# A change to a kernel

A Trainium2 kernel in raw Bass. Each change is traced through the code before it is run; then its result is given, and at the end why.

## The inputs

From the reference program:

~~~python
D_MODEL = 2048
BATCH = 1
SEQ = 256
DEPTH = 1
Q_BLOCK = 128
HEAD_WIDTH = 128
MLA_HEADS = (D_MODEL // 2) // HEAD_WIDTH
MLA_NOPE_DIM = 128
MLA_ROPE_DIM = 64
MLA_V_DIM = 128
MLA_QK_DIM = MLA_NOPE_DIM + MLA_ROPE_DIM
MLA_Q_RANK = 768
MLA_KV_RANK = 512
MLA_WIDTH = MLA_HEADS * MLA_V_DIM
FOX_HEADS = (D_MODEL // 2) // HEAD_WIDTH
FOX_HEAD_DIM = HEAD_WIDTH
FOX_WIDTH = FOX_HEADS * FOX_HEAD_DIM
D_MIX = MLA_WIDTH + FOX_WIDTH
ROPE_THETA = 10000.0
NORM_EPS = 1e-6
IN_SPLITS = (MLA_Q_RANK, MLA_KV_RANK, MLA_ROPE_DIM, MLA_WIDTH,
             FOX_WIDTH, FOX_WIDTH, FOX_WIDTH, FOX_HEADS, FOX_WIDTH)
D_IN = (MLA_Q_RANK + MLA_KV_RANK + MLA_ROPE_DIM + MLA_WIDTH
        + 4 * FOX_WIDTH + FOX_HEADS)
HEAD_DIM = 128
HEADS_PER_GROUP = 4
DILATED_GROUPS = ((128, 1), (512, 4), (2048, 16))
N_ATT_GROUPS = 3
N_ATT_HEADS = N_ATT_GROUPS * HEADS_PER_GROUP
ATT_WIDTH = N_ATT_HEADS * HEAD_DIM
ATT_OUT_WIDTH = HEADS_PER_GROUP * HEAD_DIM
ROPE_DIM = HEAD_DIM // 4
def setup_inputs(seed=0):
    out = dict(first_inputs(seed))
    for name, value in second_inputs(seed + 1).items():
        if name != "x":
            out[name + "_2"] = value
    return out
def setup_inputs(seed=0):
    import zlib
    import numpy as np
    out = dict(_drawn_inputs(seed))
    spreads = {}
    factors = {'g_q_latent': 8.0,
     'g_kv_latent': 5.775,
     'g_post': 3.767,
     'ffn1_norm_2': 3.575,
     'mix_norm_2': 2.919,
     'sg_ln_g_2': 6.772,
     'sg_ln_b_2': 30.933,
     'sg_b_2': 4.781,
     'ffn2_norm_2': 4.054,
     'b_forget': 57.032}
    for name, (base, spread) in spreads.items():
        noise = np.random.default_rng([zlib.crc32(name.encode()), seed]).standard_normal(out[name].shape)
        drawn = base * np.exp(spread * noise) if base else spread * noise
        out[name] = __import__('jax').numpy.asarray(drawn.astype(out[name].dtype))
    for name, factor in factors.items():
        out[name] = (out[name] * factor).astype(out[name].dtype)
    return out
~~~

## The kernel

This version passes the check below. Parts that the changes do not touch are left out, as marked.

~~~python
import math
from contextlib import ExitStack
import concourse.bass as bass
from concourse import mybir
F32 = mybir.dt.float32
F32R = mybir.dt.float32r
I32 = mybir.dt.int32
ACT = mybir.ActivationFunctionType
ALU = mybir.AluOpType
AX = mybir.AxisListType
P = 128
D = 2048
SEQ = 256
HALVES = SEQ // P
W = 512
KD = D // P
CHUNKS = D // W
FF = 5632
KF = FF // P
FF_CHUNKS = FF // W
QUAD = 32
QUADS = P // QUAD
TURN = HALVES * W // QUADS
EPS_RMS = 1e-6
EPS_LN = 1e-5
QR, KVR, ROPE, NOPE = 768, 512, 64, 128
HEADS = 8
QK = NOPE + ROPE
FOX = HEADS * P
C_LAT, C_GM = 0, QR + KVR + ROPE
C_FQ = C_GM + HEADS * P
C_FK, C_FV, C_FL = C_FQ + FOX, C_FQ + 2 * FOX, C_FQ + 3 * FOX
C_GF = C_FL + HEADS
LAT = QR + KVR + ROPE + HEADS
LAT2 = LAT - 2 * W
MLA_SCALE = QK ** -0.5
FOX_SCALE = P ** -0.5
MASKED = -1e30
GROUPS_M = 3
PER_GROUP = 4
ATT_W = GROUPS_M * PER_GROUP * P
SG_GROUPS = 12
SG_W = SG_GROUPS * P
DILATIONS = (1, 4, 16)
MIX_ROPE = P // 4
MIX_SCALE = P ** -0.5
W2_QKV, W2_U, W2_VS, W2_GA, W2_GS = 0, 3 * ATT_W, 3 * ATT_W + SG_W, 3 * ATT_W + 2 * SG_W, 3 * ATT_W + 2 * SG_W + D
TILES = 2
RING = 4
AHEAD = 3
G_D = KD // TILES
GAINS = {"pre": 0, "lat": 16, "ffn1": 26, "mix": 42, "ffn2": 58, "sg_b": 74}
GAIN_ROWS = 86
NORMS = ("pre", "q", "kv", "post", "ffn1", "mix", "ln", "ffn2", "final")
FIRST_UNITS = ([("lat", G_D, W), ("lat", G_D, W), ("lat", G_D, LAT2)]
               + [("uq", QR // P // TILES, W)] * 3 + [("ukv", KVR // P // TILES, W)] * 4
               + [("fox", G_D, W)] * 6 + [("gate", G_D, W)] * 4)
FIRST_GROUPS = sum(g for _, g, _ in FIRST_UNITS)
LAT2_FIRST, LAT2_END = 2 * G_D, 3 * G_D
ALL_GROUPS = (FIRST_GROUPS + CHUNKS * G_D + 2 * (FF_CHUNKS * 2 * G_D + CHUNKS * KF // TILES)
# ... lines 61 to 63 left out
MLA_STEPS = [(5 * h + d, step, h) for h in range(HEADS)
             for d, step in ((0, "heads"), (1, "scores"), (3, "probs"), (4, "values"))]
FOX_STEPS = [(48 + 4 * h + d, step, h) for h in range(HEADS)
             for d, step in ((4, "values"), (0, "heads"), (1, "scores"), (3, "probs"))]
MIX_STEPS = [(8 * h + d, step, h, g) for h in range(PER_GROUP)
# ... lines 69 to 71 left out
def two_pi_parts():
    rest, parts = 2 * math.pi, []
    for _ in range(4):
        e = math.floor(math.log2(rest)) - 7
        parts.append(math.floor(rest / 2.0 ** e) * 2.0 ** e)
        rest -= parts[-1]
    return parts + [rest]
def raw_target(group):
    n = 16 * (group // RING + 1)
    if group >= LAT2_FIRST:
        n += 16 * ((min(group, LAT2_END - RING + group % RING) - LAT2_FIRST) // RING + 1)
    return n
class Place:
    def __init__(self):
        self.n = dict(group=0, unit=0, job=0, chunk=0, ready=0, score=0, value=0, turn=0)
        self.turn, self.adds = None, {}
    def target(self, what, more=0, times=1, ring=1):
        v = times * ((self.n[what] + more) // ring)
        if self.turn is not None and self.adds.get(what):
            v = v + self.turn * (times * self.adds[what] // ring)
        return v
    def loop(self, engine, turns, adds):
        with engine.Fori(0, turns) as i:
            before = dict(self.n)
            self.turn, self.adds = i, adds
            yield i
            for k in self.n:
                assert self.n[k] - before[k] == adds.get(k, 0), k
        for k, v in adds.items():
            self.n[k] += v * (turns - 1)
        self.turn, self.adds = None, {}
def build(nc, x, positions, w_in, w_uq, w_ukv, b_forget, w_out, g_post, ffn1_w_gate_2, ffn1_w_up_2,
# ... lines 104 to 106 left out
    with ctx:
        LINE = 2048
        top = (nc.sbuf_base + LINE - 1) // LINE * LINE
        def place_at(name, shape, dt, offset):
            size = int(np_prod(shape[1:])) * 4
            assert offset + size <= nc.sbuf_usable_end, (name, offset + size, nc.sbuf_usable_end)
            return nc.alloc_sbuf_tensor_at(name, shape, dt, offset=offset), (offset + size + 31) // 32 * 32
        xres, top = place_at("xres", [P, HALVES, D], F32, top)
# ... lines 115 to 117 left out
        whi, top = place_at("whi", [P, RING, TILES, W], F32R, top)
        wlo, top = place_at("wlo", [P, RING, TILES, W], F32R, top)
# ... lines 120 to 123 left out
        stats, top = place_at("stats", [P, HALVES, 4, 6], F32, top)
        stats2, top = place_at("stats2", [P, HALVES, 4, 6], F32, top)
        moments, top = place_at("moments", [P, len(NORMS), HALVES, 2], F32, top)
# ... lines 127 to 158 left out
        h_hi, top = place_at("h_hi", [P, KF, SEQ], F32R, region)
        h_lo, top = place_at("h_lo", [P, KF, SEQ], F32R, top)
# ... lines 161 to 165 left out
        gfinal, top = place_at("gfinal", [P, D], F32, top)
# ... lines 167 to 191 left out
        h_dram = nc.dram_tensor("h_dram", (P, QUADS, TURN), F32, kind="Internal").ap()
        acc = [ctx.enter_context(nc.psum_tensor(f"acc{i}", [P, HALVES, W], F32)) for i in range(2)]
        tr = [ctx.enter_context(nc.psum_tensor(f"tr{i}", [P, W], F32)) for i in range(2)]
        s_ps = ctx.enter_context(nc.psum_tensor("s_ps", [P, W], F32))
        o_ps = ctx.enter_context(nc.psum_tensor("o_ps", [P, W], F32))
        def sem(name):
            return ctx.enter_context(nc.semaphore(name))
        raw_in = [sem(f"raw_in{i}") for i in range(RING)]
        hi_ready = sem("hi_ready")
        lo_ready = sem("lo_ready")
        group_used = sem("group_used")
        acc_free = [sem(f"acc_free{i}") for i in range(2)]
        chunk_ready = sem("chunk_ready")
        chunk_split = sem("chunk_split")
        h_left, h_landed = sem("h_left"), sem("h_landed")
        tr_done = sem("tr_done")
        tr_hi = sem("tr_hi")
        tr_free = [sem(f"tr_free{i}") for i in range(2)]
        x_in = [sem(f"x_in{c}") for c in range(CHUNKS)]
        ident_in, fix_in, rows_in, pos_in = sem("ident_in"), sem("fix_in"), sem("rows_in"), sem("pos_in")
        ones_ready, bias_in = sem("ones_ready"), sem("bias_in")
# ... lines 213 to 217 left out
        angle_ready, trig_ready = sem("angle_ready"), sem("trig_ready")
        forget_v, forget_a = sem("forget_v"), sem("forget_a")
        wsp_in, mfix_in, ln_in, gpost_in, gfinal_in = (sem("wsp_in"), sem("mfix_in"), sem("ln_in"),
                                                       sem("gpost_in"), sem("gfinal_in"))
        wsp_ready = sem("wsp_ready")
        final_gained = sem("final_gained")
        ln_centred, ln_done = sem("ln_centred"), sem("ln_done")
        vector_step = sem("vector_step")
        pool_step = sem("pool_step")
        out_ready, out_sent = [sem(f"out_ready{h}") for h in range(HALVES)], sem("out_sent")
        block = ctx.enter_context(nc.Block())
        after_first = FIRST_GROUPS + CHUNKS * G_D
        after_ffn1 = after_first + FF_CHUNKS * 2 * G_D + CHUNKS * KF // TILES
        after_mix_in = after_ffn1 + 15 * G_D
        after_mixer = after_mix_in + CHUNKS * (2 * G_D + 8) + CHUNKS * G_D
        @block.sync
        def _(sp):
            at = Place()
            def load(w, k, col, width=W, extra=None):
                slot = at.n["group"] % RING
                if at.n["group"] >= RING:
                    sp.wait_ge(lo_ready, at.target("group", 1 - RING))
                rows = w[k * TILES * P:(k + 1) * TILES * P, :].rearrange("(t p) n -> p t n", p=P)
                main = width - (HEADS if extra is not None else 0)
                cols = slice(col, col + main) if isinstance(col, int) else bass.ds(col, main)
                sp.dma_start(raw[:, slot, :, 0:main], rows[:, :, cols]).then_inc(raw_in[slot], 16)
                if extra is not None:
                    sp.dma_start(raw[:, slot, :, main:width],
                                 rows[:, :, extra:extra + HEADS]).then_inc(raw_in[slot], 16)
                at.n["group"] += 1
            def unit(w, groups, col, width=W, extra=None):
                for k in range(groups):
                    load(w, k, col, width, extra)
                at.n["unit"] += 1
            def ffn(w_gate, w_up, w_down):
                for i in at.loop(sp, FF_CHUNKS, dict(group=2 * G_D, unit=2)):
                    unit(w_gate, G_D, i * W)
                    unit(w_up, G_D, i * W)
                for c in range(CHUNKS):
                    unit(w_down, KF // TILES, c * W)
# ... lines 258 to 285 left out
            def merge_chunk(col):
                unit(w_in_2, G_D, col + W2_GA)
                unit(w_att_out_2, 2, col)
                unit(w_in_2, G_D, col + W2_GS)
                unit(w_sg_out_2, 6, col)
            merge_chunk(0)
            for i in at.loop(sp, CHUNKS - 1, dict(group=2 * G_D + 8, unit=4)):
                merge_chunk(i * W + W)
            for c in range(CHUNKS):
                unit(w_out_2, G_D, c * W)
            ffn(ffn2_w_gate_2, ffn2_w_up_2, ffn2_w_down_2)
            assert at.n["group"] == ALL_GROUPS
            for c in range(CHUNKS):
                for half in range(HALVES):
                    sp.wait_ge(out_ready[half], c + 1)
                sp.dma_start(out[:, c * W:(c + 1) * W].rearrange("(h p) n -> p h n", p=P),
                             xres[:, :, c * W:(c + 1) * W]).then_inc(out_sent, 16)
            sp.wait_ge(out_sent, 16 * CHUNKS)
        @block.gpsimd
        def _(pool):
            nc.gpsimd.memset(ones[:], 1.0).then_inc(ones_ready, 1)
            nc.gpsimd.memset(ncT[:], 0.0).then_inc(ones_ready, 1)
            pool.dma_start(bfb[:], b_forget[:, :].partition_broadcast(P)).then_inc(bias_in, 16)
            pool.wait_ge(values_done, HEADS)
            pool.dma_start(gpost[:], g_post[:, :].partition_broadcast(P)).then_inc(gpost_in, 16)
            blocks = h_dram.rearrange("(a j) q r -> q j a r", a=QUADS)
            def exchange_h_chunks(ready, done):
                for i in range(FF_CHUNKS):
                    pool.wait_ge(chunk_ready, ready + i + 1)
                    pool.dma_start(h_dram, h_turned[:]).then_inc(h_left, 16)
                    pool.wait_ge(h_left, 16 * (done + i + 1))
                    for quad in range(QUADS):
                        pool.dma_start(h_back[quad * QUAD:(quad + 1) * QUAD], blocks[quad]).then_inc(h_landed, 16)
            pool.wait_ge(group_used, after_first)
            exchange_h_chunks(FFN1_READY, 0)
            pool.wait_ge(group_used, after_ffn1)
            pool.dma_start(wsp_raw, sg_w_2.rearrange("g t s -> t g s")).then_inc(wsp_in, 16)
            pool.dma_start(mfix[:], mix_fixed).then_inc(mfix_in, 16)
            pool.dma_start(ln_g, sg_ln_g_2[:, :].partition_broadcast(P)).then_inc(ln_in, 16)
            pool.dma_start(ln_b, sg_ln_b_2[:, :].partition_broadcast(P)).then_inc(ln_in, 16)
            pool.wait_ge(ln_in, 32)
            n = 0
            for c in range(SG_W // W):
                cols = slice(c * W, (c + 1) * W)
                pool.wait_ge(ln_centred, c + 1)
                for half in range(HALVES):
                    nc.gpsimd.tensor_tensor(vs2[:, half, cols], vs2[:, half, cols], ln_g[:, cols],
                                            ALU.mult).then_inc(pool_step, 1)
                    n += 1
                    pool.wait_ge(pool_step, n)
                    nc.gpsimd.tensor_tensor(vs2[:, half, cols], vs2[:, half, cols], ln_b[:, cols],
                                            ALU.add).then_inc(ln_done, 1)
            pool.wait_ge(group_used, after_mixer)
            exchange_h_chunks(FFN2_READY, FF_CHUNKS)
            pool.wait_ge(chunk_split, CHUNKS + FFN2_READY + FF_CHUNKS)
            pool.dma_start(gfinal[:], final_norm_2[:, :].partition_broadcast(P)).then_inc(gfinal_in, 16)
        @block.tensor
        def _(pe):
            at = Place()
            def groups(count, hi, lo, width=W, k0=0):
                if at.n["unit"] >= 2:
                    pe.wait_ge(acc_free[at.n["unit"] % 2], at.target("unit", 0, 2, 2))
                if at.n["chunk"]:
                    pe.wait_ge(chunk_split, at.target("chunk"))
                pair = acc[at.n["unit"] % 2]
                for j in range(count):
                    slot = at.n["group"] % RING
                    first, final = j == 0, j == count - 1
                    def product(left, right, t, half, start=False, stop=False):
                        k = j * TILES + t
                        return nc.tensor.matmul(
                            pair[:, half, 0:width], left[:, k, half * P:(half + 1) * P], right[:, slot, t, 0:width],
                            start=start, stop=stop, skip_group_check=True)
                    pe.wait_ge(hi_ready, at.target("group", 1))
                    for t in range(TILES):
                        for half in range(HALVES):
                            product(hi, whi, t, half, start=first and t == 0)
                    for t in range(TILES):
                        for half in range(HALVES):
                            product(lo, whi, t, half)
                    pe.wait_ge(lo_ready, at.target("group", 1))
                    for t in range(TILES):
                        for half in range(HALVES):
                            last = product(hi, wlo, t, half, stop=final and t == TILES - 1)
                    last.then_inc(group_used, 1)
                    at.n["group"] += 1
                    yield j
                at.n["unit"] += 1
            def job(blocks):
                bank = at.n["job"] % 2
                if at.n["job"] >= 2:
                    pe.wait_ge(tr_free[bank], at.target("job", 0, 1, 2))
                for rows, cols, src in blocks:
                    last = nc.tensor.transpose(tr[bank][0:rows, cols], src, ident[0:src.shape[0], 0:src.shape[0]])
                last.then_inc(tr_done, 1)
                at.n["job"] += 1
            def transpose_chunk(src, col=0, tiles=4, from_input=None):
                if from_input is not None:
                    pe.wait_ge(x_in[from_input], 16)
                else:
                    pe.wait_ge(chunk_ready, at.target("ready", 1))
                    at.n["ready"] += 1
                for b in range(tiles // 2):
                    job([(P, slice(t * SEQ + half * P, t * SEQ + half * P + P),
                          src[:, half, col + (2 * b + t) * P:col + (2 * b + t + 1) * P])
                         for t in range(2) for half in range(HALVES)])
                at.n["chunk"] += 1
            def h_turns():
                at.n["ready"] += 1
                at.n["chunk"] += 1
            def chunk_is_split():
                pe.wait_ge(chunk_split, at.target("chunk"))
            def opening(j, from_input=False):
                if j < CHUNKS:
                    transpose_chunk(xres, j * W, from_input=j if from_input else None)
            def opened(j):
                if j % 2 == 0:
                    later = min(j + 1, CHUNKS) - (j * TILES // 4 + 1)
                    pe.wait_ge(chunk_split, at.n["chunk"] - later)
            def scores(terms_of):
                if at.n["score"]:
                    pe.wait_ge(scores_used, at.n["score"])
                for cols, tok, keys in ((slice(0, 256), slice(P, 2 * P), slice(0, SEQ)),
                                        (slice(256, 384), slice(0, P), slice(0, P))):
                    terms = terms_of(tok, keys)
                    for n, (left, right) in enumerate(terms):
                        last = nc.tensor.matmul(s_ps[:, cols], left, right, start=(n == 0),
                                                stop=(n == len(terms) - 1), skip_group_check=True)
                last.then_inc(scores_done, 1)
                at.n["score"] += 1
            def transposed():
                for back in (1, 2):
                    n = at.n["job"] - back
                    pe.wait_ge(tr_free[n % 2], n // 2 + 1)
            def probs(src):
                job([(P, slice(b * P, (b + 1) * P), src[:, b * P:(b + 1) * P]) for b in range(3)])
            def values(sources):
                transposed()
                if at.n["value"]:
                    pe.wait_ge(values_used, at.n["value"])
                for qb, blocks in ((0, ((2, 0),)), (1, ((0, 0), (1, 1)))):
                    terms = [(pT[:, b * P:(b + 1) * P], v[:, kb, :]) for pT, v in sources for b, kb in blocks]
                    for n, (left, right) in enumerate(terms):
                        last = nc.tensor.matmul(o_ps[:, qb * P:(qb + 1) * P], left, right, start=(n == 0),
                                                stop=(n == len(terms) - 1), skip_group_check=True)
                last.then_inc(values_done, 1)
                at.n["value"] += 1
# ... lines 433 to 553 left out
            def ffn(first_one):
                if first_one:
                    opening(0)
                    opened(0)
                for j in groups(G_D, act_hi, act_lo):
                    if first_one and j + 1 < G_D:
                        opening(j + 1)
                        opened(j + 1)
                    if not first_one and j == 3:
                        transpose_chunk(xres, 3 * W)
                    if not first_one and j == 5:
                        chunk_is_split()
                for j in groups(G_D, act_hi, act_lo):
                    pass
                for i in at.loop(pe, FF_CHUNKS - 1, dict(group=2 * G_D, unit=2, chunk=1, ready=1)):
                    for j in groups(G_D, act_hi, act_lo):
                        if j == 3:
                            h_turns()
                    for j in groups(G_D, act_hi, act_lo):
                        pass
                for c in range(CHUNKS):
                    for j in groups(KF // TILES, h_hi, h_lo):
                        if j == 3:
                            if c == 0:
                                h_turns()
                            elif first_one:
                                transpose_chunk(xres, (c - 1) * W)
                        if c == 0 and j == KF // TILES - 3:
                            chunk_is_split()
            ffn(True)
            for j in groups(G_D, act_hi, act_lo):
# ... lines 585 to 652 left out
        def _(act):
# ... lines 654 to 668 left out
            def groups(count):
                for j in range(count):
                    split_hi(AHEAD)
                    at.n["group"] += 1
                    yield j
                at.n["unit"] += 1
            def unit_ready():
                act.wait_ge(group_used, at.target("group"))
            def pair():
                return acc[at.n["unit"] % 2], acc_free[at.n["unit"] % 2]
# ... lines 679 to 696 left out
            def h_half(tile, half):
                cols = slice(tile, tile + 4) if isinstance(tile, int) else bass.ds(tile, 4)
                return (h_hi[:, cols, half * P:(half + 1) * P].rearrange("p k (a i) -> p k a i", a=QUADS),
                        h_back[:].rearrange("p a (h k i) -> p h k a i", h=HALVES, k=4)[:, half])
            def turned_hi(tile):
                act.wait_ge(h_landed, at.target("turn", 1, 16 * QUADS))
                at.n["turn"] += 1
                for half in range(HALVES):
                    hi, back = h_half(tile, half)
                    nc.scalar.activation(hi, back, ACT.Copy).then_inc(tr_hi, 1)
                at.n["chunk"] += 1
                at.n["ready"] = at.n["chunk"] - CHUNKS
            def opening(j, gain):
                if j < CHUNKS:
                    chunk_hi(act_hi, 4 * j, gain + 4 * j)
            def take_root(norm):
                n = NORMS.index(norm)
                act.wait_ge(ms_ready, n + 1)
                nc.scalar.activation(root[:, n, :], ms[:, n, :], ACT.Sqrt).then_inc(root_ready, 1)
            def load_root_table():
                nc.scalar.activation(spare[:], ms[:, 0, :], ACT.Sqrt)
            def scaled(norm, half):
                n = NORMS.index(norm)
                return rs[:, n, half:half + 1]
            def copy_out(dest, cols, norm, width=W):
                unit_ready()
                a, free = pair()
                nc.scalar.activation(dest[:, 0, cols], a[:, 0, 0:width], ACT.Copy,
                                     scale=scaled(norm, 0)).then_inc(free, 1)
            def activate(dest, func, norm):
                unit_ready()
                a, free = pair()
                for half in range(HALVES):
                    last = nc.scalar.activation(dest[:, half, :], a[:, half, :], func, scale=scaled(norm, half))
                    last.then_inc(free, 1)
            def norm_ready(norm):
                act.wait_ge(rs_ready, NORMS.index(norm) + 1)
            def job_out(dest, src_cols, rows=P):
                bank = at.n["job"] % 2
                act.wait_ge(tr_done, at.n["job"] + 1)
                nc.scalar.activation(dest, tr[bank][0:rows, src_cols], ACT.Copy).then_inc(tr_free[bank], 1)
                at.n["job"] += 1
            def softmax(src_of, scale):
                at.n["value"] += 1
                act.wait_ge(max_ready, at.n["value"])
                for qb in range(2):
                    last = nc.scalar.activation(src_of[qb], src_of[qb], ACT.Exp, bias=soft[:, 1, qb:qb + 1],
                                                scale=scale, accum_out=soft[:, 2, qb:qb + 1])
                last.then_inc(probs_ready, 1)
# ... lines 746 to 849 left out
            def ffn(norm, first_one):
                gain = GAINS[norm]
                if first_one:
                    opening(0, gain)
                for j in groups(G_D):
                    if first_one and j + 1 < G_D:
                        opening(j + 1, gain)
                    if not first_one and j == 3:
                        chunk_hi(act_hi, 12, gain + 12)
                    if j == 6:
                        take_root(norm)
                    if j == 7:
                        norm_ready(norm)
                        activate(g_sb, ACT.Silu, norm)
                for j in groups(G_D):
                    pass
                for i in at.loop(act, FF_CHUNKS - 1, dict(group=2 * G_D, unit=2, chunk=1, ready=1, turn=1)):
                    for j in groups(G_D):
                        if j == 5:
                            turned_hi(i * 4)
                        if j == 7:
                            activate(g_sb, ACT.Silu, norm)
                    for j in groups(G_D):
                        pass
                next_gain = GAINS["mix"]
                for c in range(CHUNKS):
                    for j in groups(KF // TILES):
                        if c == 0 and j == 5:
                            turned_hi(KF - 4)
                        if j == 3:
                            if c and first_one:
                                chunk_hi(act_hi, 4 * (c - 1), next_gain + 4 * (c - 1))
                        if not first_one and c == CHUNKS - 1 and j == KF // TILES - 3:
                            load_root_table()
# ... lines 884 to 905 left out
            for c in range(6):
                for j in groups(G_D):
# ... lines 908 to 921 left out
                    if j == 7:
                        if c == 3:
                            act.wait_ge(wsp_ready, 3)
                        activate((vs2 if c < 3 else u2)[:, :, c % 3 * W:(c % 3 + 1) * W], ACT.Gelu, "mix")
            def merge_chunk(first_one, i=None):
                for j in groups(G_D):
                    if first_one:
# ... lines 929 to 950 left out
                for j in groups(G_D):
                    if j == 3:
                        if c == 0:
                            chunk_hi(merged_hi, 12)
                        else:
                            chunk_hi(act_hi, 4 * (c - 1), GAINS["ffn2"] + 4 * (c - 1))
            ffn("ffn2", False)
            take_root("final")
            norm_ready("final")
            for c in range(CHUNKS):
                act.wait_ge(final_gained, c + 1)
                cols = slice(c * W, (c + 1) * W)
                nc.scalar.activation(xres[:, 0, cols], xres[:, 0, cols], ACT.Copy,
                                     scale=scaled("final", 0)).then_inc(out_ready[0], 1)
        @block.vector
        def _(dve):
            at = Place()
            steps, rotated = [0], [0]
            def settled(instruction):
                steps[0] += 1
                instruction.then_inc(vector_step, 1)
                dve.wait_ge(vector_step, steps[0])
            def split_lo(n):
                m = at.n["group"] + n
                if at.turn is None and m >= ALL_GROUPS:
                    return
                width = LAT2 if LAT2_FIRST <= m < LAT2_END else W
                slot = m % RING
                dve.wait_ge(hi_ready, at.target("group", n + 1))
                nc.vector.tensor_tensor(wlo[:, slot, :, 0:width], raw[:, slot, :, 0:width],
                                        whi[:, slot, :, 0:width].bitcast(F32), ALU.subtract).then_inc(lo_ready, 1)
            def groups(count):
                for j in range(count):
                    split_lo(AHEAD)
                    at.n["group"] += 1
                    yield j
                at.n["unit"] += 1
            def unit_ready():
                dve.wait_ge(group_used, at.target("group"))
            def pair():
                return acc[at.n["unit"] % 2], acc_free[at.n["unit"] % 2]
            def chunk_lo(hi, lo, tile, gain=None, tiles=4):
                for b in range(tiles // 2):
                    bank = at.n["job"] % 2
                    dve.wait_ge(tr_hi, at.target("chunk_job", 1))
                    if gain is None:
                        first = tile + 2 * b
                        cols = slice(first, first + 2) if isinstance(first, int) else bass.ds(first, 2)
                        last = nc.vector.tensor_tensor(
                            lo[:, cols, :], tr[bank][:].rearrange("p (t n) -> p t n", t=2),
                            hi[:, cols, :].bitcast(F32), ALU.subtract)
                    else:
                        for t in range(2):
                            k = 2 * b + t
                            last = nc.vector.scalar_tensor_tensor(
                                lo[:, tile + k, :], tr[bank][:, t * SEQ:(t + 1) * SEQ], gains[:, gain + k:gain + k + 1],
                                hi[:, tile + k, :].bitcast(F32), ALU.mult, ALU.subtract)
                    last.then_inc(tr_free[bank], 1)
                    at.n["job"] += 1
                    at.n["chunk_job"] += 1
                dve.wait_ge(tr_free[bank], at.target("job", -1, 1, 2) + 1)
                dve.sem_inc(chunk_split, 1)
                at.n["chunk"] += 1
                at.n["ready"] = at.n["chunk"] - CHUNKS
            at.n["chunk_job"] = 0
            def turned_lo(tile):
                cols = slice(tile, tile + 4) if isinstance(tile, int) else bass.ds(tile, 4)
                dve.wait_ge(h_landed, at.target("turn", 1, 16 * QUADS))
                at.n["turn"] += 1
                for half in range(HALVES):
                    dve.wait_ge(tr_hi, at.target("chunk_job", 1))
                    at.n["chunk_job"] += 1
                    tok = slice(half * P, (half + 1) * P)
# ... lines 1024 to 1026 left out
                        h_hi[:, cols, tok].bitcast(F32).rearrange("p k (a i) -> p k a i", a=QUADS), ALU.subtract)
                last.then_inc(chunk_split, 1)
                at.n["chunk"] += 1
                at.n["ready"] = at.n["chunk"] - CHUNKS
            def opening(j, gain):
                if j < CHUNKS:
                    chunk_lo(act_hi, act_lo, 4 * j, gain + 4 * j)
            def row_stats(dest, chunk, src, half):
                return nc.vector.bn_stats(dest[:, half, chunk, :], src)
            def mean_square(norm, source, count, eps, centred=False):
                n = NORMS.index(norm)
                for half in range(HALVES):
                    last = nc.vector.bn_aggr(moments[:, n, half, :], source[:, half, 0:count, :])
                settled(last)
                mean, var = moments[:, n, :, 0], moments[:, n, :, 1]
                if centred:
                    nc.vector.tensor_scalar(ms[:, n, :], var, eps, None, ALU.add).then_inc(ms_ready, 1)
                else:
                    settled(nc.vector.tensor_tensor(ms[:, n, :], mean, mean, ALU.mult))
                    nc.vector.scalar_tensor_tensor(ms[:, n, :], ms[:, n, :], eps, var,
                                                   ALU.add, ALU.add).then_inc(ms_ready, 1)
            def row_scale(norm):
                n = NORMS.index(norm)
                dve.wait_ge(root_ready, n + 1)
                nc.vector.reciprocal(rs[:, n, :], root[:, n, :]).then_inc(rs_ready, 1)
            def norm_ready(norm):
                dve.wait_ge(rs_ready, NORMS.index(norm) + 1)
            def scaled(norm, half):
                n = NORMS.index(norm)
                return rs[:, n, half:half + 1]
            def copy_out(dest, cols, norm, width=W):
                unit_ready()
                a, free = pair()
                nc.vector.tensor_scalar(dest[:, 1, cols], a[:, 1, 0:width], scaled(norm, 1), None,
                                        ALU.mult).then_inc(free, 1)
            def unit_out(u):
                dve.wait_ge(acc_free[u % 2], 2 * (u // 2 + 1))
            def job_out(dest, src_cols, rows=P, factor=None):
                bank = at.n["job"] % 2
                dve.wait_ge(tr_done, at.n["job"] + 1)
                if factor is None:
                    last = nc.vector.tensor_copy(dest, tr[bank][0:rows, src_cols])
                else:
                    last = nc.vector.tensor_scalar(dest, tr[bank][0:rows, src_cols], factor, None, ALU.mult)
                last.then_inc(tr_free[bank], 1)
                at.n["job"] += 1
            def rotate(x1, x2, cos, sin, tmp, out1=None, out2=None):
                if rotated[0]:
                    dve.wait_ge(rope_ready, rotated[0])
                rotated[0] += 1
                nc.vector.tensor_tensor(tmp[0], x1, cos, ALU.mult)
                nc.vector.tensor_tensor(tmp[1], x2, sin, ALU.mult)
                nc.vector.tensor_tensor(tmp[2], x2, cos, ALU.mult)
                settled(nc.vector.tensor_tensor(tmp[3], x1, sin, ALU.mult))
                nc.vector.tensor_tensor(x1 if out1 is None else out1, tmp[0], tmp[1], ALU.subtract)
                nc.vector.tensor_tensor(x2 if out2 is None else out2, tmp[2], tmp[3], ALU.add).then_inc(rope_ready, 1)
            def masked_scores(dest, mask, add=None):
                dve.wait_ge(scores_done, at.n["score"] + 1)
                for qb, cols, m in ((1, slice(0, 256), mask), (0, slice(256, 384), mask[:, P:2 * P])):
                    if add is None:
                        last = nc.vector.tensor_tensor(dest[:, cols], s_ps[:, cols], m, ALU.add)
                    else:
                        last = nc.vector.scalar_tensor_tensor(dest[:, cols], s_ps[:, cols], add[qb], m, ALU.add, ALU.add)
                last.then_inc(scores_used, 1)
                at.n["score"] += 1
            def row_max(blocks, axis, scale):
                dve.wait_ge(scores_used, at.n["score"])
                for qb, b in enumerate(blocks):
                    last = nc.vector.tensor_reduce(soft[:, 0, qb:qb + 1], b, axis, ALU.max)
                settled(last)
                nc.vector.tensor_scalar(soft[:, 1, :], soft[:, 0, :], -scale, None, ALU.mult).then_inc(max_ready, 1)
            def values_out(dest, col):
                at.n["value"] += 1
                dve.wait_ge(probs_ready, at.n["value"])
                settled(nc.vector.reciprocal(soft[:, 3, :], soft[:, 2, :]))
                dve.wait_ge(values_done, at.n["value"])
                for qb in range(HALVES):
                    last = nc.vector.tensor_scalar(dest[:, qb, col:col + P], o_ps[:, qb * P:(qb + 1) * P],
                                                   soft[:, 3, qb:qb + 1], None, ALU.mult)
                last.then_inc(values_used, 1)
            def add_residual(c, factor):
                unit_ready()
                a, free = pair()
                cols = slice(c * W, (c + 1) * W)
                nc.vector.scalar_tensor_tensor(xres[:, :, cols], a[:], factor, xres[:, :, cols],
                                               ALU.mult, ALU.add).then_inc(free, 2)
                dve.wait_ge(free, at.target("unit", 0, 2, 2) + 2)
                for half in range(HALVES):
                    last = row_stats(stats, c, xres[:, half, cols], half)
                last.then_inc(chunk_ready, 1)
            at.n["job"] += 1
            dve.wait_ge(tr_free[0], 1)
            opening(0, GAINS["pre"])
            split_lo(0)
            split_lo(1)
            opening(1, GAINS["pre"])
            split_lo(2)
            opening(2, GAINS["pre"])
            def residual_stats(pair_of_chunks):
                for c in (2 * pair_of_chunks, 2 * pair_of_chunks + 1):
                    for half in range(HALVES):
                        last = row_stats(stats, c, xres[:, half, c * W:(c + 1) * W], half)
                settled(last)
# ... lines 1130 to 1283 left out
            def gate_chunk(c):
                u = 16 + c
                unit_out(u)
                dve.wait_ge(values_used, at.n["value"])
                cols = slice(c * W, (c + 1) * W)
                nc.vector.tensor_tensor(o_sb[:, :, cols], o_sb[:, :, cols], gate_tmp, ALU.mult).then_inc(chunk_ready, 1)
# ... lines 1290 to 1304 left out
            def post_gain(c, a, free):
                cols = slice(c * W, (c + 1) * W)
                for half in range(HALVES):
                    nc.vector.tensor_tensor(o_sb[:, half, cols], a[:, half, :], gpost[:, cols],
                                            ALU.mult).then_inc(free, 1)
# ... lines 1310 to 1332 left out
            def post_chunk(c):
                cols = slice(c * W, (c + 1) * W)
                for half in range(HALVES):
                    last = nc.vector.scalar_tensor_tensor(xres[:, half, cols], o_sb[:, half, cols], scaled("post", half),
                                                          xres[:, half, cols], ALU.mult, ALU.add)
                last.then_inc(chunk_ready, 1)
            def final_gain(c):
                cols = slice(c * W, (c + 1) * W)
                for half in range(HALVES):
                    last = nc.vector.tensor_tensor(xres[:, half, cols], xres[:, half, cols], gfinal[:, cols], ALU.mult)
                last.then_inc(final_gained, 1)
            def ffn(norm, first_one):
# ... lines 1345 to 1365 left out
                def gated():
                    norm_ready(norm)
                    unit_ready()
                    dve.wait_ge(acc_free[(at.n["unit"] - 1) % 2], at.target("unit", -1, 2, 2) + 2)
                    a, free = pair()
                    for half in range(HALVES):
                        last = nc.vector.scalar_tensor_tensor(h_sb[:, half, :], a[:, half, :], scaled(norm, half),
                                                              g_sb[:, half, :], ALU.mult, ALU.mult)
                        last.then_inc(free, 1)
                    dve.wait_ge(free, at.target("unit", 0, 2, 2) + 2)
                    nc.vector.transpose(h_turned[:].rearrange("p q (m i) -> p m q i", i=QUAD),
                                        h_sb[:].rearrange("p h (k q j) -> p (h k) q j", q=QUADS, j=QUAD)
                                        ).then_inc(chunk_ready, 1)
                for j in groups(G_D):
                    if j == 7:
# ... lines 1381 to 1388 left out
                next_gain = GAINS["mix"]
                for c in range(CHUNKS):
                    for j in groups(KF // TILES):
                        if c == 0 and j == 5:
                            turned_lo(KF - 4)
                        if j == 3:
                            if c and first_one:
                                chunk_lo(act_hi, act_lo, 4 * (c - 1), next_gain + 4 * (c - 1))
                        if j == KF // TILES - 1:
                            add_residual(c, 0.5)
                            if not first_one:
                                if c == 0:
                                    dve.wait_ge(gfinal_in, 16)
                                dve.wait_ge(chunk_ready, at.n["ready"] + c + 1)
                                if c == CHUNKS - 1:
                                    mean_square("final", stats, 4, EPS_RMS)
                                else:
                                    final_gain(c)
            ffn("ffn1", True)
            for j in groups(G_D):
                if j == 3:
                    chunk_lo(act_hi, act_lo, 12, GAINS["mix"] + 12)
                if j == 6:
                    mean_square("mix", stats, 4, EPS_RMS)
                    row_scale("mix")
                if j == 7:
# ... lines 1415 to 1505 left out
            def merge_chunk(first_one, i=None):
# ... lines 1507 to 1516 left out
                for j in groups(2):
                    if first_one and j == 0:
                        chunk_lo(sg_hi, sg_lo, 8)
                    if j == 1:
                        unit_ready()
                        dve.wait_ge(acc_free[(at.n["unit"] - 1) % 2], at.target("unit", -1, 2, 2) + 2)
                        a, free = pair()
                        nc.vector.tensor_tensor(mixed[:, :, :], a[:], sig_a, ALU.mult).then_inc(free, 2)
                for j in groups(G_D):
                    pass
                for j in groups(6):
                    if j == 5:
                        unit_ready()
                        dve.wait_ge(acc_free[(at.n["unit"] - 1) % 2], at.target("unit", -1, 2, 2) + 2)
                        dve.wait_ge(acc_free[at.n["unit"] % 2], at.target("unit", -2, 2, 2) + 2)
                        a, free = pair()
                        nc.vector.tensor_tensor(sig_g, a[:], sig_g, ALU.mult).then_inc(free, 2)
                        dve.wait_ge(free, at.target("unit", 0, 2, 2) + 2)
                        nc.vector.tensor_tensor(mixed, mixed, sig_g, ALU.add).then_inc(chunk_ready, 1)
            merge_chunk(True)
            for i in at.loop(dve, CHUNKS - 1, dict(group=2 * G_D + 8, unit=4, job=2, chunk=1, chunk_job=2, ready=1)):
# ... lines 1538 to 1541 left out
                        if c == 0:
                            chunk_lo(merged_hi, merged_lo, 12)
                        else:
                            chunk_lo(act_hi, act_lo, 4 * (c - 1), GAINS["ffn2"] + 4 * (c - 1))
                    if j == 7:
                        add_residual(c, 1.0)
            ffn("ffn2", False)
            row_scale("final")
            norm_ready("final")
            for c in range(CHUNKS):
                cols = slice(c * W, (c + 1) * W)
                if c == 1:
                    final_gain(CHUNKS - 1)
                dve.wait_ge(final_gained, c + 1)
                nc.vector.tensor_scalar(xres[:, 1, cols], xres[:, 1, cols], scaled("final", 1), None,
                                        ALU.mult).then_inc(out_ready[1], 1)
def np_prod(shape):
    n = 1
    for s in shape:
        n *= s
    return n
_INS = ["x", "positions", "w_in", "w_uq", "w_ukv", "b_forget", "w_out", "g_post", "ffn1_w_gate_2", "ffn1_w_up_2",
        "ffn1_w_down_2", "w_in_2", "sg_ln_g_2", "sg_ln_b_2", "sg_w_2", "w_att_out_2", "w_sg_out_2", "w_out_2",
        "ffn2_w_gate_2", "ffn2_w_up_2", "ffn2_w_down_2", "final_norm_2"]
_DROP = {"x", "w_in", "w_uq", "w_ukv", "w_out", "ffn1_w_gate_2", "ffn1_w_up_2", "ffn1_w_down_2", "w_in_2", "sg_w_2",
         "w_att_out_2", "w_sg_out_2", "w_out_2", "ffn2_w_gate_2", "ffn2_w_up_2", "ffn2_w_down_2"}
_BY_ROW = ["g_pre", "g_q_latent", "g_kv_latent", "ffn1_norm_2", "mix_norm_2", "ffn2_norm_2", "sg_b_2"]
# ... lines 1569 to 1580 left out
        before = (s >= t) if d == 1 else ((t - s) % d == 0)
# ... lines 1582 to 1589 left out
def kernel(**inputs):
# ... lines 1591 to 1604 left out
    for name, a in arrays.items():
        args.append(nc.dram_tensor(name, a.shape, mybir.dt.from_np(a.dtype), kind="ExternalInput").ap())
    args.append(nc.dram_tensor("out", (SEQ, D), F32, kind="ExternalOutput").ap())
# ... lines 1608 to 1611 left out
~~~

## The check

Each version is built for the chip and then run in the instruction-level simulator with its race detector on. The run must end, and the outputs must be finite and agree with the reference within bounds. A version can fail by a data race, a semaphore race, a deadlock, NaN or inf, wrong values, a read of memory that it has not written, or a refusal by the build. The simulator fills memory that was never written with NaN and refuses most reads of bytes that still belong to an earlier tile. The race detector takes semaphore waits and drains, with what follows from them, as order. Queue order serves between TensorE's matmuls and transposes, except in the row-tile case below; on another engine it does not order a compute instruction's write after an earlier compute instruction's read, whatever the distance. It also counts as data races, when nothing orders them, two engines on one PSUM bank and 32-partition quadrant, reads included; two matmuls from different row tiles of one tiling mode into one bank and quadrant; and two Pool instructions in which different Q7 cores both read or both write the same 16 partitions, the cores being counted from each operand's start partition. A wait on an engine's compute instruction covers its earlier compute instructions. Most reads of SBUF or PSUM bytes last written under another tensor's name are refused, padding included.

## Change 1, to the kernel above

~~~diff
--- before.py
+++ after.py
@@ -200,6 +200,7 @@
         hi_ready = sem("hi_ready")
         lo_ready = sem("lo_ready")
         group_used = sem("group_used")
+        half_used = sem("half_used")
         acc_free = [sem(f"acc_free{i}") for i in range(2)]
         chunk_ready = sem("chunk_ready")
         chunk_split = sem("chunk_split")
@@ -296,11 +297,11 @@
             ffn(ffn2_w_gate_2, ffn2_w_up_2, ffn2_w_down_2)
             assert at.n["group"] == ALL_GROUPS
             for c in range(CHUNKS):
-                for half in range(HALVES):
+                for half in reversed(range(HALVES)):
                     sp.wait_ge(out_ready[half], c + 1)
-                sp.dma_start(out[:, c * W:(c + 1) * W].rearrange("(h p) n -> p h n", p=P),
-                             xres[:, :, c * W:(c + 1) * W]).then_inc(out_sent, 16)
-            sp.wait_ge(out_sent, 16 * CHUNKS)
+                    sp.dma_start(out[half * P:(half + 1) * P, c * W:(c + 1) * W],
+                                 xres[:, half, c * W:(c + 1) * W]).then_inc(out_sent, 16)
+            sp.wait_ge(out_sent, 16 * CHUNKS * HALVES)
         @block.gpsimd
         def _(pool):
             nc.gpsimd.memset(ones[:], 1.0).then_inc(ones_ready, 1)
@@ -342,7 +343,7 @@
         @block.tensor
         def _(pe):
             at = Place()
-            def groups(count, hi, lo, width=W, k0=0):
+            def groups(count, hi, lo, width=W, k0=0, ends_by_half=False):
                 if at.n["unit"] >= 2:
                     pe.wait_ge(acc_free[at.n["unit"] % 2], at.target("unit", 0, 2, 2))
                 if at.n["chunk"]:
@@ -357,6 +358,19 @@
                             pair[:, half, 0:width], left[:, k, half * P:(half + 1) * P], right[:, slot, t, 0:width],
                             start=start, stop=stop, skip_group_check=True)
                     pe.wait_ge(hi_ready, at.target("group", 1))
+                    if ends_by_half and final:
+                        pe.wait_ge(lo_ready, at.target("group", 1))
+                        for half in range(HALVES):
+                            for t in range(TILES):
+                                product(hi, whi, t, half)
+                            for t in range(TILES):
+                                product(lo, whi, t, half)
+                            for t in range(TILES):
+                                last = product(hi, wlo, t, half, stop=t == TILES - 1)
+                            last.then_inc((half_used, group_used)[half], 1)
+                        at.n["group"] += 1
+                        yield j
+                        continue
                     for t in range(TILES):
                         for half in range(HALVES):
                             product(hi, whi, t, half, start=first and t == 0)
@@ -572,7 +586,7 @@
                     for j in groups(G_D, act_hi, act_lo):
                         pass
                 for c in range(CHUNKS):
-                    for j in groups(KF // TILES, h_hi, h_lo):
+                    for j in groups(KF // TILES, h_hi, h_lo, ends_by_half=not first_one and c == CHUNKS - 1):
                         if j == 3:
                             if c == 0:
                                 h_turns()
@@ -957,8 +971,8 @@
             ffn("ffn2", False)
             take_root("final")
             norm_ready("final")
-            for c in range(CHUNKS):
-                act.wait_ge(final_gained, c + 1)
+            act.wait_ge(final_gained, CHUNKS - 1)
+            for c in range(CHUNKS - 1):
                 cols = slice(c * W, (c + 1) * W)
                 nc.scalar.activation(xres[:, 0, cols], xres[:, 0, cols], ACT.Copy,
                                      scale=scaled("final", 0)).then_inc(out_ready[0], 1)
@@ -1033,10 +1047,12 @@
                     chunk_lo(act_hi, act_lo, 4 * j, gain + 4 * j)
             def row_stats(dest, chunk, src, half):
                 return nc.vector.bn_stats(dest[:, half, chunk, :], src)
-            def mean_square(norm, source, count, eps, centred=False):
+            def aggregate(norm, source, count, half):
+                return nc.vector.bn_aggr(moments[:, NORMS.index(norm), half, :], source[:, half, 0:count, :])
+            def mean_square(norm, source, count, eps, centred=False, aggregated=0):
                 n = NORMS.index(norm)
-                for half in range(HALVES):
-                    last = nc.vector.bn_aggr(moments[:, n, half, :], source[:, half, 0:count, :])
+                for half in range(aggregated, HALVES):
+                    last = aggregate(norm, source, count, half)
                 settled(last)
                 mean, var = moments[:, n, :, 0], moments[:, n, :, 1]
                 if centred:
@@ -1114,6 +1130,19 @@
                 for half in range(HALVES):
                     last = row_stats(stats, c, xres[:, half, cols], half)
                 last.then_inc(chunk_ready, 1)
+            def add_last_residual(c, factor):
+                a, free = pair()
+                cols = slice(c * W, (c + 1) * W)
+                for half in range(HALVES):
+                    if half == 0:
+                        dve.wait_ge(half_used, 1)
+                    else:
+                        unit_ready()
+                    settled(nc.vector.scalar_tensor_tensor(xres[:, half, cols], a[:, half, :], factor, xres[:, half, cols],
+                                                           ALU.mult, ALU.add))
+                    settled(row_stats(stats, c, xres[:, half, cols], half))
+                    if half == 0:
+                        settled(aggregate("final", stats, 4, 0))
             at.n["job"] += 1
             dve.wait_ge(tr_free[0], 1)
             opening(0, GAINS["pre"])
@@ -1395,14 +1424,15 @@
                             if c and first_one:
                                 chunk_lo(act_hi, act_lo, 4 * (c - 1), next_gain + 4 * (c - 1))
                         if j == KF // TILES - 1:
-                            add_residual(c, 0.5)
-                            if not first_one:
-                                if c == 0:
-                                    dve.wait_ge(gfinal_in, 16)
-                                dve.wait_ge(chunk_ready, at.n["ready"] + c + 1)
-                                if c == CHUNKS - 1:
-                                    mean_square("final", stats, 4, EPS_RMS)
-                                else:
+                            if not first_one and c == CHUNKS - 1:
+                                add_last_residual(c, 0.5)
+                                mean_square("final", stats, 4, EPS_RMS, aggregated=1)
+                            else:
+                                add_residual(c, 0.5)
+                                if not first_one:
+                                    if c == 0:
+                                        dve.wait_ge(gfinal_in, 16)
+                                    dve.wait_ge(chunk_ready, at.n["ready"] + c + 1)
                                     final_gain(c)
             ffn("ffn1", True)
             for j in groups(G_D):
@@ -1548,13 +1578,15 @@
             ffn("ffn2", False)
             row_scale("final")
             norm_ready("final")
-            for c in range(CHUNKS):
+            dve.wait_ge(final_gained, CHUNKS - 1)
+            for c in range(CHUNKS - 1):
                 cols = slice(c * W, (c + 1) * W)
-                if c == 1:
-                    final_gain(CHUNKS - 1)
-                dve.wait_ge(final_gained, c + 1)
                 nc.vector.tensor_scalar(xres[:, 1, cols], xres[:, 1, cols], scaled("final", 1), None,
                                         ALU.mult).then_inc(out_ready[1], 1)
+            cols = slice((CHUNKS - 1) * W, CHUNKS * W)
+            for half in reversed(range(HALVES)):
+                nc.vector.scalar_tensor_tensor(xres[:, half, cols], xres[:, half, cols], scaled("final", half),
+                                               gfinal[:, cols], ALU.mult, ALU.mult).then_inc(out_ready[half], 1)
 def np_prod(shape):
     n = 1
     for s in shape:
~~~

### Trace

1. Hunks in order.
 - New semaphore `half_used`.
 - SP output: per chunk, half 1 then half 0, each with its own wait on `out_ready[half]` and its own DMA. `out_sent` target becomes 16*4*2 = 128.
 - PE `groups`: new argument `ends_by_half`. The final group of such a unit waits `lo_ready` first, then does six matmuls for half 0 (incrementing `half_used`) and six for half 1 (incrementing `group_used`).
 - PE `ffn`: passes that argument only for ffn2, c = 3.
 - ACT tail: one wait `final_gained >= 3`, then chunks 0..2 of half 0 only.
 - DVE: `aggregate`, `mean_square(..., aggregated)`, and `add_last_residual`, which omits `acc_free` and `chunk_ready` increments.
 - DVE `ffn`: c = 3 of ffn2 uses the new function; chunks 0..2 keep `final_gain`.
 - DVE tail: half 1 of chunks 0..2, then chunk 3 for half 1 and half 0 by `scalar_tensor_tensor`, each with `.then_inc(out_ready[half], 1)`.

2. PE final group. KF // TILES = 22, so `final` is j = 21 and `first` is j = 0; omitting `start` there is consistent with accumulation. Products per half are hi*whi, lo*whi and hi*wlo for t = 0, 1: six, as before. `stop` falls on the last of each half. Only the order of the sums changes. `at.n["group"]` rises once and `group_used` once, so the total count holds; `continue` still reaches `at.n["unit"] += 1` after the loop.

3. Does the early `lo_ready` wait make a cycle? DVE `groups` runs `split_lo(AHEAD)` before each yield, so group j = 21 was split three trips before DVE yields 21. The new `half_used` wait comes inside that body, after the split. ACT's `split_hi` body is left out, but its loop calls it ahead too, and it does not depend on `half_used`. No cycle appears.

4. PSUM while DVE reads half 0. `acc` is `[P, HALVES, W]` F32: 512*4 = 2048 bytes per half, one bank each. DVE reads `a[:, 0, :]` after `half_used >= 1`; PE then writes only `pair[:, 1, ...]`, the other bank. The Trainium skill's PSUM page makes a collision a matter of bank and quadrant, so distinct banks are clear. The `half_used` increment sits on the last half-0 matmul itself, and matmuls complete in program order. It is incremented once in the kernel, since only one unit sets the flag.

5. Half 1 of `add_last_residual` calls `unit_ready()`: `group_used >= at.n["group"]`, and DVE raises its group before yielding, so the target includes group 21. PE reaches it with the half-1 increment. Closed.

6. Statistics. Each residual and each `row_stats` of chunk 3 is `settled`. Chunks 0..2 of `stats` were covered by `dve.wait_ge(chunk_ready, at.n["ready"] + c + 1)`. `aggregate("final", stats, 4, 0)` therefore reads four written entries per row, and it is settled. `mean_square` with `aggregated=1` does half 1 and settles before reading `moments` of both halves. `ms_ready` still rises once for "final".

7. Are removed increments missed? `acc_free` of the last unit would serve a later PE unit; none follows. `chunk_ready` for chunk 3 was awaited by the removed branch only; Pool's exchanges and PE's transposes use earlier values. `final_gained` reaches 3 (c = 0, 1, 2), and both new waits ask CHUNKS - 1 = 3. No hang there.

8. Chunk 3 at the tail. `scalar_tensor_tensor` multiplies by `scaled("final", half)` and `gfinal`, both SBUF. `norm_ready("final")` covers `rs`; `gfinal_in >= 16` was awaited at c = 0. The preceding read of xres chunk 3 by `row_stats` was settled, so the in-place write is ordered. Applying gain and scale together gives the same value.

9. Output counts. `out_ready[1]` gets three increments from DVE `tensor_scalar` and one from chunk 3: four, all DVE, in issue order. `out_ready[0]` gets three from ACT (`.then_inc(out_ready[0], 1)` in the c loop) and one from DVE (`out_ready[half]` with half = 0). Total four, so SP's waits of 1, 2, 3, 4 all finish. No deadlock, and `out_sent` reaches 128.

10. Does each `out_ready[0]` value have one meaning? Question: can DVE's increment land before ACT's third? DVE's path after `norm_ready("final")` is `dve.wait_ge(final_gained, 3)`, three `tensor_scalar`, then two `scalar_tensor_tensor`. None waits on ACT's three final activations. ACT's own path waits `rs_ready` and `final_gained`, neither later than DVE's start. The two chains run independently.

11. Followed with values. SP at c = 0 asks `out_ready[0] >= 1`, at c = 1 asks 2, at c = 2 asks 3. Intended: ACT chunks 0, 1, 2. Possible: ACT finishes chunks 0 and 1, DVE finishes chunk 3 half 0, and the count is 3. SP then sends `xres[:, 0, 1024:1536]` while ACT may still be writing it. The preceding `out_ready[1] >= 3` wait orders only DVE's half-1 work, so it does not close this. The skill's overview states engines run in parallel and synchronise only through semaphores.

12. Does likely timing rescue it? DVE has five instructions before the increment against ACT's three, so the usual order is probably benign and values probably correct. That is no order by semaphore; the wait of 3 can be met by different increments. Previously every `out_ready[0]` increment came from ACT alone.

13. SP's final wait `out_sent >= 128` is the full total, so sharing that semaphore among eight DMAs is harmless. For contrast, `acc_free` is also incremented by ACT and DVE, but its PE wait asks the full sum for a unit, so either order is fine. `out_ready[0]` is awaited at partial sums, which is the difference.

14. Left-out lines (`split_hi`, `chunk_hi`, `turned_lo`, part of `ffn`) do not touch this printed tail. Ranking: the mixed ACT and DVE increments on `out_ready[0]`, with partial-sum waits on SP, exist on every schedule as an unordered pair. The data overlap on xres half 0 is its consequence and needs unlucky timing. The forecast is a semaphore race at SP's waits on `out_ready[0]`; the half-split PSUM work itself is expected to be sound.

Verdict before the run: it fails with a semaphore race (chance of passing: 7 in 100).

### Result

The version failed with a semaphore race.

~~~text
SemaphoreRace: SP (I-1548) waits for semaphore $153 out_ready0 >= 1, which can be met by Activation (I-13226) (incremented it to 1) and also by DVE (I-15715) (incremented it to 4): on hardware the wait may pass after either.
~~~

## Trying a fix

Steps 10 and 11 found it. I-13226 is an Activation increment of out_ready0, and I-15715 is DVE's half-0 increment for chunk 3, counted as the 4th; SP's I-1548, waiting for 1, accepts either. Chunk 3 needs a count that only DVE raises, and `out_ready[1]` is one.

~~~diff
--- before.py
+++ after.py
@@ -299,5 +299,8 @@
             for c in range(CHUNKS):
                 for half in reversed(range(HALVES)):
-                    sp.wait_ge(out_ready[half], c + 1)
+                    if c == CHUNKS - 1 and half == 0:
+                        sp.wait_ge(out_ready[1], CHUNKS + 1)
+                    else:
+                        sp.wait_ge(out_ready[half], c + 1)
                     sp.dma_start(out[half * P:(half + 1) * P, c * W:(c + 1) * W],
                                  xres[:, half, c * W:(c + 1) * W]).then_inc(out_sent, 16)
@@ -1587,5 +1590,5 @@
             for half in reversed(range(HALVES)):
                 nc.vector.scalar_tensor_tensor(xres[:, half, cols], xres[:, half, cols], scaled("final", half),
-                                               gfinal[:, cols], ALU.mult, ALU.mult).then_inc(out_ready[half], 1)
+                                               gfinal[:, cols], ALU.mult, ALU.mult).then_inc(out_ready[1], 1)
 def np_prod(shape):
     n = 1
~~~

`out_ready[0]` is now raised by ACT alone, to 3, and SP asks it for 1, 2 and 3. `out_ready[1]` is raised by DVE alone: 1 to 3 for half 1, 4 for chunk 3 half 1, 5 for half 0, and SP asks for each in that order. `out_sent` still reaches 128. The remaining risk is a data race in the tail that the first stop hid; the printed waits appear to cover it. Chance of passing: 90 in 100.

The patched version passed the check.

The run confirms that the semaphore race is gone and that no other fault stops the patched version; it was not run on a chip. The patch cures the fault and gives up no overlap, since SP already waited for chunk 3's half 1 before half 0. "Chunk 3 needs a count that only DVE raises" is too strong: a DVE wait for `out_ready[0]` to reach 3 before its half-0 instruction would also do. No other printed place needs mending.

## Why change 1 failed

A wait for at least a count is safe when each increment it does not count is ordered after the wait or after the increments it does count. The message shows the checker holding SP to this. Before the change all increments of `out_ready[0]` came from ACT, in the order of the chunks.

A chip could be harmed: the skill's overview says engines run in parallel and synchronise only through semaphores, so SP could send a half-0 slice that ACT has not yet scaled. That ACT has three instructions to finish while DVE has five is a matter of timing and gives no order.

The trace in hindsight. The forecast was right. Steps 9 to 11 decided it. The trace followed the wait for 3; the message names the wait for 1, which is the same fault. Recounted: 22 groups, six products per half, `out_sent` 16*4*2 = 128 and `final_gained` 3 hold. DVE's five tail instructions include the one that increments, so four come before it. The "same value" of step 8 holds only up to rounding, since the scale now multiplies before the gain. Step 2 says that the order of the sums changes, which is false: within each half the six products keep their order, and only the interleaving of the two halves changes.

The trace named no second fault, and the patched version keeps the half-split matmuls and passes, so the conclusions of steps 2 to 6 stand in the checker's terms. Step 3 leaned partly on `split_hi`, whose body is left out.

To carry over. When some increments of a semaphore move to another engine while a consumer still waits on its partial counts, check for each such wait that every increment it does not count is ordered after the wait or after the increments it counts. Otherwise, count the moved increments on a semaphore that the new engine alone raises.
